# A change to a kernel

A Trainium2 kernel in raw Bass. Each change is traced through the code before it is run; then its result is given, and at the end why.

## The inputs

From the reference program:

~~~python
D_MODEL = 1024
BATCH = 1
SEQ = 1024
DEPTH = 1
DEC_BATCH = 1
DEC_SEQ = 512
PAST_LEN = 128
D_MIX = D_MODEL
D_RWKV = D_MIX // 2
RWKV_HEAD = 64
RWKV_HEADS = D_RWKV // RWKV_HEAD
D_HGRN = D_MIX - D_RWKV
HGRN_HEAD = 128
HGRN_HEADS = D_HGRN // HGRN_HEAD
DECAY_LORA = 64
AAA_LORA = 64
GATE_LORA = 128
HGRN_CHUNK = 32
N_GROUPS = 4
EXPERTS_PER_GROUP = 8
N_EXPERTS = N_GROUPS * EXPERTS_PER_GROUP
TOP_K_IN_GROUP = 2
D_EXPERT = 512
MOE_BLOCK = 128
NORM_EPS = 1e-6
HGRN_NORM_EPS = 1e-5
LNX_EPS = RWKV_HEAD * 1e-5
C_R = 0
C_K = C_R + D_RWKV
C_V = C_K + D_RWKV
C_WD = C_V + D_RWKV
C_AD = C_WD + 2 * DECAY_LORA
C_GD = C_AD + 2 * AAA_LORA
C_RWKV_END = C_GD + GATE_LORA
C_Q = C_RWKV_END
C_F = C_Q + D_HGRN
C_I = C_F + 2 * D_HGRN
C_G = C_I + D_HGRN
D_IN = C_G + D_HGRN
kernel_name = "hymba_rwkv7_hgrn2_hmoe_encoder"
~~~

The reference program's inputs, by name, type and shape:

~~~text
x_prompt: float32 [1, 1024, 1024]
x_sample: float32 [1, 512, 1024]
norm1_w: float32 [1, 1024]
w_in: float32 [1, 1024, 4480]
mu_shift: float32 [1, 1920]
rwkv_w0: float32 [1, 2, 512]
rwkv_w2: float32 [1, 2, 64, 512]
rwkv_a0: float32 [1, 2, 512]
rwkv_a2: float32 [1, 2, 64, 512]
rwkv_g2: float32 [1, 128, 512]
rwkv_k_k: float32 [1, 512]
rwkv_k_a: float32 [1, 512]
rwkv_r_k: float32 [1, 8, 64]
rwkv_lnx_w: float32 [1, 512]
rwkv_lnx_b: float32 [1, 512]
hgrn_lb: float32 [2, 2, 512]
hgrn_gnorm_w: float32 [1, 128]
w_out: float32 [1, 1024, 1024]
norm2_w: float32 [1, 1024]
router_group_w: float32 [1, 1024, 4]
router_group_b: float32 [1, 4]
router_expert_w: float32 [1, 1024, 32]
router_expert_b: float32 [1, 32]
moe_w_gate: float32 [1, 32, 1024, 512]
moe_w_up: float32 [1, 32, 1024, 512]
moe_w_down: float32 [1, 32, 512, 1024]
final_norm_w: float32 [1024]
~~~

## The kernel

This version passes the check below. Parts that the changes do not touch are left out, as marked.

~~~python
from contextlib import ExitStack
import numpy as np
import concourse.bass as bass
from concourse import mybir
F32 = mybir.dt.float32
I32 = mybir.dt.int32
U32 = mybir.dt.uint32
ALU = mybir.AluOpType
ACT = mybir.ActivationFunctionType
AX_X = mybir.AxisListType.X
P = 128
D = 1024
KT = D // P
SEQ_P, SEQ_S = 1024, 512
T = SEQ_P + SEQ_S
SPAN = 512
SPANS = T // SPAN
TILES = T // P
# ... lines 19 to 23 left out
CW = SPAN // CH
# ... lines 25 to 29 left out
NG, EG, NE, DE = 4, 8, 32, 512
KD = DE // P
NBLK = 2 * T // P + NE - 1
# ... lines 33 to 41 left out
FINISHED = [t for c in range(TILES) for t in sorted({c, mirror(c)}) if max(t, mirror(t)) == c]
# ... lines 43 to 48 left out
    last = SEQ_P // CH - 1
    return last - c if c <= last else last + CHUNKS - c
WAY = (slice(None), slice(None, None, -1))
class Marks:
    def __init__(self, sem, names, base=0):
        self.sem, self.names, self.base, self.k = sem, names.split(), base, 0
    def inc(self, name):
        assert self.names[self.k] == name, (self.names[self.k], name)
        self.k = (self.k + 1) % len(self.names)
        return self.sem, 1
    def ago(self, name, step, back):
        return None if isinstance(step, int) and step < back else self.at(name, step - back)
    def at(self, name, step):
        return self.sem, step * len(self.names) + (self.base + self.names.index(name) + 1)
class Bank:
    def __init__(self, made, read):
        self.made, self.read, self.use = made, read, {}
# ... lines 66 to 73 left out
class Kernel:
    def __init__(self, nc, args, outs, upto):
        self.nc, self.a, self.outs, self.upto = nc, args, outs, upto
        self.ctx = ExitStack()
        self.spent = []
    def sem(self, name):
        handle = self.nc.alloc_semaphore(name)
        self.spent.append(handle)
        return handle
    def dram(self, name, shape, dt=F32):
        return self.nc.dram_tensor(name, shape, dt, kind="Internal").ap()
    def build(self):
        nc = self.nc
        with self.ctx:
# ... lines 88 to 92 left out
            self.pool_turn = self.nc.alloc_semaphore("pool_turn")
# ... lines 94 to 107 left out
            with ExitStack() as hctx:
                self.hT = hctx.enter_context(nc.sbuf_tensor("hT", [P, KT, T], F32))
# ... lines 110 to 114 left out
                    self.h_w_loaded = [nc.alloc_semaphore(f"h_w_loaded{q}") for q in range(3)]
                    if self.upto >= 2:
                        self.norm_and_project_rwkv()
                    spent, self.spent = self.spent, []
                    if self.upto >= 4:
                        self.mix_rwkv_project_hgrn(spent)
# ... lines 121 to 127 stand in the diff
            self.wg, self.wu, self.wd = [weight("wg0", [P, KT, DE])], [weight("wu0", [P, KT, DE])], [weight("wd0", [P, KD, D])]
            self.wg.append(weight("wg1", [P, KT, DE]))
            self.wg_loaded, self.wu_loaded, self.wd_loaded = ([self.sem(f"e_{n}_loaded{u}") for u in range(2)]
                                                              for n in ("wg", "wu", "wd"))
            if self.upto >= 5:
                self.mix_hgrn_project_out()
            self.e_slots = sb("e_slots", [P, NBLK + 4, 3], U32)
            self.e_tok = sb("e_tok", [P, NBLK + 4, 12], U32)
            self.e_quarter = sb("e_quarter", [P, 4], U32)
            self.e_row = sb("e_row", [P, 4], U32)
            self.e_idx = [sb(f"e_idx{u}", [P, 4], U32) for u in range(2)]
# ... lines 139 to 170 left out
    def waits(self, eng, *waits):
        for w in waits:
            if w is not None:
                eng.wait_ge(*w)
# ... lines 175 to 178 left out
    def store_tokens(self, eng, dst, src, s, cols, sem):
# ... lines 180 to 183 left out
        for q in range(P // CH):
            first = step_of(s * CW + q)
            rows = by_step[:, first - (CW - P // CH):first + 1:P // CH][:, ::-1]
            eng.dma_start(rows, tiles[q * CH:(q + 1) * CH]).then_inc(sem, 16)
    def make_constants(self, pool, made):
        nc = self.nc
        nc.gpsimd.memset(self.ident[:], 0.0).then_inc(made, 1)
        nc.gpsimd.memset(self.headsum[:], 1.0).then_inc(made, 1)
        nc.gpsimd.memset(self.centre[:], -1.0 / RH).then_inc(made, 1)
        pool.wait_ge(made, 3)
        nc.gpsimd.affine_select(out=self.ident[:], in_=self.ident[:], compare_op=ALU.not_equal, fill=1.0,
                                base=0, pattern=[[-1, P]], channel_multiplier=1).then_inc(made, 1)
        nc.gpsimd.affine_select(out=self.headsum[:, 0:RH], in_=self.headsum[:, 0:RH], compare_op=ALU.is_gt,
                                fill=0.0, base=RH, pattern=[[0, RH]], channel_multiplier=-1).then_inc(made, 1)
        nc.gpsimd.affine_select(out=self.headsum[:, RH:], in_=self.headsum[:, RH:], compare_op=ALU.is_ge,
                                fill=0.0, base=-RH, pattern=[[0, RH]], channel_multiplier=1).then_inc(made, 1)
# ... lines 200 to 204 left out
        nc.gpsimd.affine_select(out=self.centre[:], in_=self.centre[:], compare_op=ALU.not_equal, fill=1.0 - 1.0 / RH,
                                base=0, pattern=[[-1, P]], channel_multiplier=1).then_inc(made, 1)
    def norm_and_project_rwkv(self):
# ... lines 208 to 210 left out
        at = [s * SPAN if s < SEQ_P // SPAN else s * SPAN + 2 for s in range(SPANS)]
        W = T + 2
        with ExitStack() as ctx:
            sb = lambda n, s, dt=F32: ctx.enter_context(nc.sbuf_tensor(n, s, dt))
            psum = lambda n: ctx.enter_context(nc.psum_tensor(n, [P, SPAN], F32))
# ... lines 216 to 225 left out
            RING, RING_S = 6, 4
# ... lines 227 to 242 left out
            x, junk = [spans[:, u * D:(u + 1) * D] for u in range(RING)], spans[:, RING * D:]
            xs = [w[:].rearrange("p c k -> p (c k)") for w in (*kbst, *arst)]
            pt = [four[:, 2 * u:2 * u + 2].rearrange("p h n -> p (h n)") for u in range(2)]
            ss, rs, nw = sb("n_ss", [P, TILES]), sb("n_rs", [P, TILES]), sb("n_w", [P, KT])
            x_loaded = [self.sem(f"n_x_loaded{u}") for u in range(RING)]
# ... lines 248 to 251 left out
            scaled_by = [Marks(self.sem(f"n_scaled{u}"), "scaled") for u in range(2)]
            dve_n = Marks(self.sem("n_dve_inverse"), "meansq inverse")
# ... lines 254 to 258 left out
            scaled = lambda t: scaled_by[t % 2].at("scaled", t // 2)
# ... lines 260 to 290 left out
            with nc.Block() as block:
# ... lines 292 to 398 left out
                def _(eng):
# ... lines 400 to 436 left out
                    def aux_a(j, s, u):
# ... lines 438 to 441 left out
                        def by_row_half(name, i, src):
                            made = {}
# ... lines 444 to 518 left out
                def _(eng):
                    def squares(t):
                        self.waits(eng, (x_loaded[t % RING], (t // RING + 1) * 16), act_q.ago("squares", t, 1))
                        nc.scalar.activation(junk, x[t % RING], ACT.Square, accum_out=ss[:, t:t + 1]
                                             ).then_inc(*act_q.inc("squares"))
                    def normed(t):
                        if t + 1 < TILES:
                            squares(t + 1)
                        self.waits(eng, dve_n.at("meansq", t))
                        nc.scalar.activation(rs[:, t:t + 1], rs[:, t:t + 1], ACT.Sqrt).then_inc(*act_r.inc("root"))
                        if t % 2 == 0:
                            self.waits(eng, dve_n.at("inverse", t), pe_t.ago("transposed", t, RING_S))
                            nc.scalar.activation(xs[t % RING_S], x[t % RING], ACT.Copy, scale=rs[:, t:t + 1]
                                                 ).then_inc(*scaled_by[0].inc("scaled"))
# ... lines 533 to 540 left out
                    def norm_sq(v):
                        if v < NORMS:
                            j, s = divmod(v, SPANS)
                            self.waits(eng, dve_mix.at("mixed0", j + 1), pe_norm.ago("turned", v, 1))
                            nc.scalar.activation(ksq[:], mixed[(j + 1) % 2][0][:, at[s]:at[s] + SPAN], ACT.Square,
                                                 scale=k_k[:, j:j + 1]).then_inc(*act_norm.inc("sq"))
# ... lines 547 to 784 left out
    def mix_rwkv_project_hgrn(self, spent):
# ... lines 786 to 789 left out
        RING = 4
# ... lines 791 to 1277 left out
                    def scaled(m, s):
                        d, u = m % 2, (3 * m + s) % 2
                        self.waits(eng, act_e.at(f"ek{s}", m))
                        nc.vector.tensor_tensor(kqst[u][:, 1, WAY[d]], split(qs[:, span(s)]), kqst[u][:, 1, WAY[d]], ALU.mult
                                                ).then_inc(*dve_q.inc(f"Q{s}"))
                        nc.vector.tensor_tensor(kqst[u][:, 0, WAY[d]], split(kf[m % 2][:, span(s)]), kqst[u][:, 0, WAY[d]],
                                                ALU.mult).then_inc(*dve_q.inc(f"K{s}"))
# ... lines 1285 to 1376 left out
        self.token = [sb(f"q_token{k}", [P, TILES, 3], U32) for k in range(2)]
        self.gate = [token[:, :, 2].bitcast(F32) for token in self.token]
        self.cleared = self.sem("q_cleared")
        self.gd, self.ge, self.gcand, self.goh = (sb("q_" + n, [P, NT, NG]) for n in ("gd", "ge", "gcand", "goh"))
        self.gmax, self.gmin, self.gsum, self.pg, self.inv, self.m1, self.m2, self.diff, self.e2, self.lowest = (
            sb("q_" + n, [P, NT]) for n in ("gmax", "gmin", "gsum", "pg", "inv", "m1", "m2", "diff", "e2", "lowest"))
# ... lines 1383 to 1387 left out
        self.before = [sb(f"q_before{u}", [P, NT, NE]) for u in range(2)]
# ... lines 1389 to 1478 left out
        v.tensor_scalar(self.inv[:], self.e2[:], 1.0, None, ALU.add).then_inc(*dve.inc("add"))
# ... lines 1480 to 1498 left out
    def scatter(self, eng, g):
        self.waits(eng, self.dve_q.at("g2", g), self.dve_q.at("dest1", g), (self.cleared, 16 * NUNIT // P))
        for t in FINISHED[2 * g:2 * g + 2]:
            for k in range(2):
                self.nc.gpsimd.indirect_dma_start(
                    self.slots, bass.IndirectOffsetOnAxis(ap=self.dest[k][:, t:t + 1], axis=0), self.token[k][:, t], None
                ).then_inc(self.scattered, 16)
    def mix_hgrn_project_out(self):
# ... lines 1507 to 1512 left out
        ITEMS = PAIRS * SPANS
        UNITS = ITEMS + TILES
        LAST_PAIR = TILES // 2 - 1
        RING_B, RING_G, RING_X = 2, 2, 3
        EARLY = 6
        with ExitStack() as ctx:
# ... lines 1519 to 1635 left out
                def late(name, n, cost, *more):
                    if 0 <= n < TILES:
                        out.append((name, (n,) + more, cost, 0))
# ... lines 1639 to 1730 left out
            with nc.Block() as block:
# ... lines 1732 to 1759 left out
                        nc.gpsimd.tensor_tensor(rwkv(k), rwkv(k), by_k(ob[u][:]), ALU.add).then_inc(*pool_sum.inc("sum"))
# ... lines 1761 to 1767 left out
                def _(sp):
# ... lines 1769 to 1778 left out
                    def load_y(k):
                        if k >= ITEMS:
                            return
                        u, rows = k % RING_B, self.ytok[:, tile(FINISHED[k])]
# ... lines 1783 to 1846 left out
                    def r_next(k):
# ... lines 1848 to 1852 left out
                        elif k == KY:
                            self.waits(sp, self.index.at("unused", 0))
                            rows = self.slots.rearrange("(p k) o -> p k o", p=P)
# ... lines 1856 to 1874 left out
                def _(eng):
# ... lines 1876 to 1936 left out
                    def half(n, h, part):
                        begun = PAIRS if n < EARLY else 0
# ... lines 1939 to 1966 left out
                def _(eng):
# ... lines 1968 to 1970 left out
                    def out(c, d):
                        t, second = goes_to(c, d)
                        if not second:
                            self.waits(eng, bank_o.full(("o", c, d)),
                                       dve_x.at("x1", FIRST_OUT.index(t)) if t in FIRST_OUT else None)
                            rows = hgrn(t)
                            if d:
                                rows = rows.rearrange("p j (c k) -> p j c k", k=CH)[:, :, ::-1]
# ... lines 1979 to 2000 left out
                    def n_wide(k):
                        if is_r(k):
                            self.waits(eng, bank_x.full(("wide", k)), (scales_loaded, 16 * 3))
                            for i in range(PAIRS):
                                last = nc.scalar.activation(rwkv(k)[:, i], ps_x[:, i * P:(i + 1) * P], ACT.Identity,
                                                            scale=lnw[:, i:i + 1], bias=lnb[:, i:i + 1])
# ... lines 2007 to 2011 left out
                    def x1(n):
# ... lines 2013 to 2017 left out
                        nc.scalar.activation(by_k(work[n % RING_X][:]), self.x1_of(FINISHED[n]), ACT.Square,
                                             accum_out=ss[:, n:n + 1]).then_inc(*act_t.inc("sq"))
# ... lines 2020 to 2028 left out
                def _(eng):
# ... lines 2030 to 2083 left out
                    def out(c, d):
                        t, second = goes_to(c, d)
                        if second:
                            self.waits(eng, bank_o.full(("o", c, d)), bank_o.done(("o", mirror(c), 1 - d)))
                            rows = hgrn(t)
                            if d:
                                rows = rows.rearrange("p j (c k) -> p j c k", k=CH)[:, :, ::-1]
# ... lines 2091 to 2107 left out
                    def n_inv(k):
# ... lines 2109 to 2111 left out
                        if is_r(k):
                            self.waits(eng, dve_inv.at("inv", k), bank_x.full(("wide", k - 2)))
                            by_pair = lambda ap: ap.rearrange("p (pos w) i n -> p w i pos n", w=2)
                            for w, name in enumerate(("even", "odd")):
                                out = wide[k % 2][:].rearrange("p (i w h n) -> p w i h n", i=2, w=2, h=2)[:, w]
                                rows, inv = (by_pair(ap)[:, w, :, WAY[w]] for ap in (by_head(rwkv(k)), each_head(r)))
                                nc.vector.tensor_tensor(out, rows, inv, ALU.mult).then_inc(*dve_norm.inc(name))
# ... lines 2119 to 2124 left out
                    def n_wide(k):
                        if not is_r(k):
                            u, rows = k % RING_G, hgrn(FINISHED[k - ITEMS])
# ... lines 2128 to 2132 left out
                            nc.vector.tensor_tensor(rows, rows, by_k(gt[u][:]), ALU.mult).then_inc(*dve_h.inc("gated"))
                    def x1(n):
                        u = n % RING_X
                        if n < EARLY:
                            self.waits(eng, pe_out.at("out", n), pool_x.at("high", n))
                            nc.vector.tensor_tensor(rwkv(n), by_k(ps_out[:, 0:SPAN]), rwkv(n), ALU.add)
                            nc.vector.tensor_tensor(hgrn(FINISHED[n]), by_k(ps_out[:, SPAN:]), upper(n), ALU.add
                                                    ).then_inc(*dve_x.inc("x1"))
                            return
                        self.waits(eng, pe_out.at("out", n), (x_loaded[u], (n // RING_X + 1) * 16))
                        nc.vector.tensor_tensor(self.x1_of(FINISHED[n]), by_k(ps_out[:]), by_k(work[u][:]), ALU.add
                                                ).then_inc(*dve_x.inc("x1"))
                    def msq(n):
                        self.waits(eng, act_t.at("sq", n))
                        nc.vector.tensor_scalar(rq[:, n:n + 1], ss[:, n:n + 1], 1.0 / D, EPS_2, ALU.mult, ALU.add
                                                ).then_inc(*dve_t.inc("meansq"))
                    def h2n(n):
                        self.waits(eng, act_t.at("root", n))
                        nc.vector.reciprocal(rq[:, n:n + 1], rq[:, n:n + 1]).then_inc(*dve_t.inc("inv"))
                        self.waits(eng, dve_t.at("inv", n))
# ... lines 2153 to 2166 left out
    def route(self):
        nc = self.nc
        G = TILES // 2 - 1
        NJ = (T - 1) // P
        with ExitStack() as ctx:
            sb = lambda n, s, dt=F32: ctx.enter_context(nc.sbuf_tensor("q_" + n, s, dt))
            part_i, even_i, limit_i = sb("part_i", [P, 1], I32), sb("even_i", [P, NBLK // 2], I32), sb("limit_i", [P, NJ], I32)
            part, even, limit = sb("part", [P, 1]), sb("even", [P, NBLK // 2]), sb("limit", [P, NJ])
            ones = sb("ones", [P, NE])
            over = sb("over", [P, NE, NJ])
            nb, end, past, skip = (sb(n, [P, NE]) for n in ("nb", "end", "past", "skip"))
            which, begun_at, unit_f, rounds_f = (sb(n, [P, 1]) for n in ("which", "begun_at", "unit_f", "rounds_f"))
            begun = sb("begun", [P, NBLK // 2])
            table = sb("table", [P, 2, CH])
            ps_rank = ctx.enter_context(nc.psum_tensor("q_ps_rank", [P, 2 * P], F32))
            ps_count = ctx.enter_context(nc.psum_tensor("q_ps_count", [P, NE], F32))
            ps_table = ctx.enter_context(nc.psum_tensor("q_ps_table", [P, 2 * P], F32))
# ... lines 2184 to 2190 stand in the diff
                @block.gpsimd
                def _(eng):
                    for q in range(4):
                        nc.gpsimd.memset(self.e_quarter[CH * q:CH * q + CH], q).then_inc(self.e_quarters, 1)
                    self.waits(eng, (self.e_quarters, 4))
                    nc.gpsimd.iota(part_i[:], [[0, 1]], base=0, channel_multiplier=1)
                    nc.gpsimd.iota(even_i[:], [[2, NBLK // 2]], base=0, channel_multiplier=0)
                    nc.gpsimd.iota(limit_i[:], [[P, NJ]], base=P, channel_multiplier=0).then_inc(*pool.inc("limits"))
                    self.scatter(eng, G)
# ... lines 2200 to 2210 left out
                def _(eng):
# ... lines 2212 to 2219 left out
                    last.then_inc(*pe.inc("table"))
                @block.vector
                def _(eng):
# ... lines 2223 to 2228 left out
                    v.tensor_copy(part[:], part_i[:]).then_inc(*dve.inc("part"))
# ... lines 2230 to 2235 left out
                    v.tensor_tensor(over[:], ps_count[:].unsqueeze(2).broadcast_to((P, NE, NJ)),
                                    limit[:].unsqueeze(1).broadcast_to((P, NE, NJ)), ALU.is_gt).then_inc(*dve.inc("over"))
# ... lines 2238 to 2244 left out
                    v.tensor_scalar(past[:], end[:], part[:, 0:1], None, ALU.is_le).then_inc(*dve.inc("past"))
                    after("past")
                    v.tensor_reduce(which[:], past[:], AX_X, ALU.add).then_inc(*dve.inc("which"))
# ... lines 2248 to 2250 left out
                    v.scalar_tensor_tensor(unit_f[:], which[:], float(T // P), part[:], ALU.mult, ALU.add
                                           ).then_inc(*dve.inc("unit"))
                    after("unit")
                    v.tensor_tensor(unit_f[:], unit_f[:], begun_at[:], ALU.subtract).then_inc(*dve.inc("unit1"))
                    v.tensor_scalar(which[:], which[:], float(NE - 1), None, ALU.min).then_inc(*dve.inc("last"))
                    after("last", "unit1")
                    v.tensor_scalar(table[:, 0], ones[:], which[:, 0:1], None, ALU.mult).then_inc(*dve.inc("table0"))
                    v.tensor_scalar(table[:, 1], ones[:], unit_f[:, 0:1], None, ALU.mult).then_inc(*dve.inc("table1"))
                    self.waits(eng, pe.at("table", 0))
                    v.tensor_copy(self.expert[0:CH], ps_table[0:CH, 0:NBLK]).then_inc(*dve.inc("expert"))
                    v.tensor_copy(self.unit[0:CH], ps_table[0:CH, P:P + NBLK + 4]).then_inc(*dve.inc("unit_i"))
                    v.tensor_scalar(begun[:], even[:], end[:, NE - 1:NE], None, ALU.is_lt).then_inc(*dve.inc("begun"))
# ... lines 2263 to 2269 stand in the diff
    def load_up(self, sp, e, u):
        src = self.a["moe_w_up"][0].rearrange("e (p c) n -> (e p) c n", c=KT)[bass.ds(e * P, P)]
        sp.dma_start(self.wu[u][:], src).then_inc(self.wu_loaded[u], 16)
    def load_down(self, sp, e, u):
        src = self.a["moe_w_down"][0].rearrange("e (c p) n -> p (e c) n", p=P)[:, bass.ds(e * KD, KD)]
        sp.dma_start(self.wd[u][:], src).then_inc(self.wd_loaded[u], 16)
    def by_unit(self):
        return self.slots.rearrange("(b p) o -> b p o", p=P)
    def unit_of(self, eng, b):
        return eng.value_load(self.unit[0:1, b], min_val=0, max_val=NUNIT - 1)
    def load_slots(self, eng, b, unit):
        src = self.slots.rearrange("(b j g) k -> b g j k", j=CH, g=4)[bass.ds(unit, 1)]
# ... lines 2282 to 2287 left out
    def gather(self, eng, b, u, at):
        self.nc.gpsimd.tensor_copy(self.e_row[:].unsqueeze(1), self.e_tok[:, at, 0:12:3]).then_inc(self.e_row_made, 1)
        self.waits(eng, (self.e_row_made, b + 1))
        eng.sem_inc(self.pool_turn, 1)
        self.nc.gpsimd.tensor_tensor(self.e_idx[u][:], self.e_row[:], self.e_quarter[:], ALU.add).then_inc(self.e_idx_made, 1)
        self.waits(eng, (self.e_idx_made, b + 1))
        for g in range(4):
            eng.sem_inc(self.pool_turn, 1)
# ... lines 2296 to 2299 left out
    def experts_and_final_norm(self):
        nc = self.nc
        with ExitStack() as ctx:
            sb = lambda n, s, dt=F32: ctx.enter_context(nc.sbuf_tensor("e_" + n, s, dt))
            psum = lambda n, w: ctx.enter_context(nc.psum_tensor("e_ps_" + n, [P, w], F32))
            wg, wu, wd = self.wg, self.wu, self.wd
            slots, x = self.e_slots, self.e_x
            row = [sb(f"row{u}", [P, 2], U32) for u in range(2)]
            gate = [r[:, 1:2].bitcast(F32) for r in row]
            xT, y = ([sb(f"{n}{u}", [P, D]) for u in range(2)] for n in ("xT", "y"))
# ... lines 2310 to 2337 stand in the diff
            dve_x = Marks(self.sem("e_dve_x"), "turned")
            down = lambda b: pe.at("late", b + 1)
            y_act, y_dve = (lambda b: act.at("y", b + 1)), (lambda b: dve.at("y", b + 1))
# ... lines 2341 to 2362 stand in the diff
                        self.hold_sp(sp, pe.at("up", half * 2 - 2))
                        self.load_up(sp, first, 0)
                        self.hold_sp(sp, pe.at("gate", half * 2 - 1))
                        self.load_gate(sp, second, 1)
                        self.hold_sp(sp, down(half * 2 - 2))
                        self.load_down(sp, first, 0)
                        self.hold_sp(sp, pe.at("up", half * 2 - 1))
                        self.load_up(sp, second, 1)
# ... lines 2371 to 2377 stand in the diff
                        self.waits(sp, dve_n.at("out", t))
                        row = t * P if t * P < SEQ_P else t * P - SEQ_P
                        sp.dma_start(self.outs[int(t * P >= SEQ_P)][0, row:row + P], rows[t]).then_inc(out_stored, 16)
                    sp.wait_ge(out_stored, TILES * 16)
                @block.gpsimd
                def _(eng):
# ... lines 2384 to 2390 stand in the diff
                            self.load_tokens(eng, slice(b, b + 1), self.unit_of(eng, slice(b, b + 1)), tok_loaded)
                        for b in range(4):
                            self.load_slots(eng, slice(b, b + 1), self.unit_of(eng, slice(b, b + 1)))
                        self.waits(eng, dve_x.at("turned", 0), (tok_loaded, 48))
                        self.gather(eng, 2, 0, slice(2, 3))
                        def freed(u, half):
                            self.waits(eng, (y_stored[u], half * 16))
                            eng.sem_inc(y_free, 1)
                        def scatter(b, u):
                            self.waits(eng, (row_made, b + 1), y_act(b), y_dve(b))
                            eng.sem_inc(self.pool_turn, 1)
                            nc.gpsimd.indirect_dma_start(
# ... lines 2403 to 2414 stand in the diff
                            unit = self.unit_of(eng, bass.ds(b + 4, 1))
                            self.load_tokens(eng, bass.ds(b + 4, 1), unit, tok_loaded)
# ... lines 2417 to 2427 stand in the diff
                def _(eng):
                    eng.sem_inc(pe.sem, 6)
                    def wide(b, u, half, name):
                        w, ps, loaded = {"gate": (wg, ps_g, self.wg_loaded), "up": (wu, ps_u, self.wu_loaded)}[name]
                        self.hold_pe(eng, (loaded[u], half * 16 + 16))
                        for q in range(KD):
                            for c in range(KT):
# ... lines 2435 to 2447 stand in the diff
                        gate = wide(b, u, half, "gate")
                        if isinstance(b, int) and b == 0:
                            gate.then_inc(pe.sem, 2)
                            pe.inc("gate"), pe.inc("late")
                        else:
                            gate.then_inc(*pe.inc("gate"))
# ... lines 2454 to 2468 stand in the diff
                    eng.sem_inc(act.sem, 2)
                    def scaled(b, u):
                        self.waits(eng, down(b), (y_free, b + 1), (row_made, b + 1))
                        return nc.scalar.activation(y[u][:, 0:512], ps_y[:, 0:512], ACT.Copy, scale=gate[u])
                    def body(b, u, half):
                        self.waits(eng, pe.at("gate", b), dve.at("hid", b - 1))
                        made = nc.scalar.activation(silu[:], ps_g, ACT.Silu)
                        if isinstance(b, int) and b == 0:
                            made.then_inc(act.sem, 2)
                            act.inc("silu"), act.inc("y")
# ... lines 2479 to 2500 stand in the diff
                                            x[u][:].rearrange("p g (i c) -> p g c i", c=KT)).then_inc(*dve_x.inc("turned"))
                    turn(0, 0, 0)
                    def scaled(b, u):
                        self.waits(eng, down(b), (y_free, b + 1), (row_made, b + 1))
                        return nc.vector.tensor_scalar(y[u][:, 512:], ps_y[:, 512:], gate[u], None, ALU.mult)
                    def body(b, u, half):
                        turn(b + 1, 1 - u, half + u)
                        if not (isinstance(b, int) and b == 0):
                            scaled(b - 1, 1 - u).then_inc(*dve.inc("y"))
                        self.waits(eng, pe.at("up", b), act.at("silu", b), down(b - 2))
                        made = nc.vector.tensor_tensor(hid[u][:], ps_u, silu[:], ALU.mult)
                        if isinstance(b, int) and b == 0:
                            made.then_inc(dve.sem, 2)
# ... lines 2514 to 2539 stand in the diff
        "router_group_w", "router_group_b", "router_expert_w", "router_expert_b", "moe_w_gate", "moe_w_up",
        "moe_w_down", "final_norm_w"]
_OUTS = [(1, SEQ_P, D), (1, SEQ_S, D)]
def kernel(**inputs):
    import concourse.bacc as _bacc
# ... lines 2545 to 2552 left out
    outs = [nc.dram_tensor(f"out_{i}_dram", shape, F32, kind="ExternalOutput").ap() for i, shape in enumerate(_OUTS)]
# ... lines 2554 to 2556 left out
~~~

## The check

Each version is built for the chip and then run in the instruction-level simulator with its race detector on. The run must end, and the outputs must be finite and agree with the reference within bounds. A version can fail by a data race, a semaphore race, a deadlock, NaN or inf, wrong values, a read of memory that it has not written, or a refusal by the build. The simulator fills memory that was never written with NaN and refuses most reads of bytes that still belong to an earlier tile.

## Change 1, to the kernel above

~~~diff
--- before.py
+++ after.py
@@ -121,7 +121,7 @@
             self.dest = [sb(f"dest{k}", [P, TILES], U32) for k in range(2)]
             self.expert = sb("expert", [P, NBLK], I32)
             self.unit = sb("unit", [P, NBLK + 4], I32)
-            self.rounds = sb("rounds", [P, 1], I32)
+            self.ahead = sb("ahead", [P, 1], I32)
             self.routing_tiles(sb)
             self.y = sb("y", [P, 2 * PAIRS, T])
             weight = lambda n, s: sb("e_" + n, s)
@@ -2184,7 +2184,7 @@
             pool = Marks(self.sem("q_pool"), "limits")
             dve = Marks(self.sem("q_plan"), "part even limit ones over nb nb1 end past which skip begun_at unit unit1 last "
                         "table0 table1 expert unit_i "
-                        "begun rounds_f rounds")
+                        "begun rounds_f ahead")
             pos = Marks(self.sem("q_pos"), "pos")
             pe = Marks(self.sem("q_pe_plan"), "rank count table")
             with nc.Block() as block:
@@ -2263,7 +2263,7 @@
                     after("begun")
                     v.tensor_reduce(rounds_f[:], begun[:], AX_X, ALU.add).then_inc(*dve.inc("rounds_f"))
                     after("rounds_f")
-                    v.tensor_copy(self.rounds[:], rounds_f[:]).then_inc(*dve.inc("rounds"))
+                    v.tensor_scalar(self.ahead[:], rounds_f[:], 1.0, None, ALU.subtract).then_inc(*dve.inc("ahead"))
     def load_gate(self, sp, e, u):
         src = self.a["moe_w_gate"][0].rearrange("e (p c) n -> (e p) c n", c=KT)[bass.ds(e * P, P)]
         sp.dma_start(self.wg[u][:], src).then_inc(self.wg_loaded[u], 16)
@@ -2310,28 +2310,31 @@
             silu, hid = sb("silu", [P, DE]), [sb(f"hid{u}", [P, DE]) for u in range(2)]
             ps_gu, ps_y = psum("gu", 2 * DE), psum("y", D)
             ps_g, ps_u = ps_gu[:, 0:DE], ps_gu[:, DE:]
-            fw, token_at = sb("fw", [P, D]), sb("token_at", [P, T])
-            of_token = sb("of_token", [P, T])
-            last_token, eps = sb("last_token", [P, 1]), sb("eps", [P, 1])
-            ss, rq = sb("ss", [P, TILES]), sb("rq", [P, TILES])
+            fw, eps = sb("fw", [P, D]), sb("eps", [P, 1])
+            ss, rq = sb("ss", [P, TILES + 3]), sb("rq", [P, TILES + 2])
+            of_sample = [sb(f"of_sample{u}", [P, 1], U32) for u in range(2)]
+            late_rows = [x[u][:].rearrange("p g n -> p (g n)") for u in range(2)]
             rows = [self.y[:].rearrange("p a b -> p (a b)")[:, t * D:(t + 1) * D] for t in range(TILES)]
             junk = [wg[0][:].rearrange("p a b -> p (a b)")[:, u * D:(u + 1) * D] for u in range(2)]
-            ps_last = [psum("last0", D)[:], psum("last1", D)[:], ps_gu[:]]
             slots_loaded, tok_loaded = self.e_slots_loaded, self.e_tok_loaded
             row_made = self.sem("e_place_made")
             y_free = self.sem("e_y_free")
             x_loaded = self.e_x_loaded
             y_stored = [self.sem(f"e_y_stored{u}") for u in range(2)]
-            all_but_last_added = self.sem("c_all_but_last_added")
+            most_added = self.sem("c_most_added")
             fw_loaded = self.sem("c_fw_loaded")
             rows_loaded = [self.sem(f"c_rows_loaded{t}") for t in range(TILES)]
             out_stored = self.sem("c_out_stored")
             table = self.sem("c_table")
-            dve_last = Marks(self.sem("c_dve_last"), "token matched")
-            pe_last = Marks(self.sem("c_pe_last"), "product")
-            dve_sum = Marks(self.sem("c_dve_sum"), "sum")
+            late_loaded = [self.sem(f"c_late_loaded{u}") for u in range(2)]
+            late_stored = [self.sem(f"c_late_stored{u}") for u in range(2)]
+            sample_made = self.sem("c_sample_made")
             act_n = Marks(self.sem("c_act"), "sq root")
             dve_n = Marks(self.sem("c_dve_normed"), "inv out")
+            act_late = Marks(self.sem("c_act_late"), "sq0 root0 left right root1")
+            dve_late = Marks(self.sem("c_dve_late"), "inv0 out0 left right both inv1 out1")
+            pe_left = self.sem("c_pe_left")
+            AT = (3, 2, 7)
             pe = Marks(self.sem("e_pe"), "gate late up", base=6)
             act = Marks(self.sem("e_act"), "silu y", base=2)
             dve = Marks(self.sem("e_dve"), "y hid", base=2)
@@ -2341,22 +2344,22 @@
             def blocks(eng, body, last):
                 body(0, 0, 0)
                 body(1, 1, 0)
-                rounds = eng.value_load(self.rounds[0:1, 0:1], min_val=1, max_val=NBLK // 2)
-                with eng.Fori(1, rounds) as half:
+                ahead = eng.value_load(self.ahead[0:1, 0:1], min_val=NE // 2 - 1, max_val=NBLK // 2 - 1)
+                with eng.Fori(1, ahead) as half:
                     for u in range(2):
                         body(half * 2 + u, u, half)
-                last(rounds * 2, rounds)
+                last(ahead * 2, ahead)
             with nc.Block() as block:
                 @block.sync
                 def _(sp):
                     expert = lambda b: sp.value_load(self.expert[0:1, bass.ds(b, 1)], min_val=0, max_val=NE - 1)
-                    rounds = sp.value_load(self.rounds[0:1, 0:1], min_val=1, max_val=NBLK // 2)
+                    ahead = sp.value_load(self.ahead[0:1, 0:1], min_val=NE // 2 - 1, max_val=NBLK // 2 - 1)
                     second = expert(1)
                     self.waits(sp, (x_loaded[0], 64))
                     self.load_gate(sp, second, 1)
                     self.load_up(sp, second, 1)
                     self.load_down(sp, second, 1)
-                    with sp.Fori(1, rounds) as half:
+                    with sp.Fori(1, ahead + 1) as half:
                         first, second = expert(half * 2), expert(half * 2 + 1)
                         self.hold_sp(sp, pe.at("gate", half * 2 - 2))
                         self.load_gate(sp, first, 0)
@@ -2371,7 +2374,7 @@
                         self.hold_sp(sp, down(half * 2 - 1))
                         self.load_down(sp, second, 1)
                     sp.dma_start(fw[:], self.a["final_norm_w"].partition_broadcast(P)).then_inc(fw_loaded, 16)
-                    self.waits(sp, (all_but_last_added, 1))
+                    self.waits(sp, (most_added, 1))
                     for t in range(TILES):
                         sp.dma_start(rows[t], self.total[t * P:(t + 1) * P]).then_inc(rows_loaded[t], 16)
                     for t in range(TILES):
@@ -2384,7 +2387,6 @@
                     with nc.allow_non_contiguous_dma(reason="pairs of indices"):
                         eng.sem_inc(y_free, 2)
                         nc.gpsimd.memset(eps[:], 1e-6).then_inc(table, 1)
-                        nc.gpsimd.iota(of_token[:].bitcast(I32), [[1, T]], base=0, channel_multiplier=0).then_inc(table, 1)
                         self.waits(eng, (tok_loaded, 16))
                         self.gather(eng, 1, 1, slice(1, 2))
                         for b in range(2, 4):
@@ -2403,12 +2405,14 @@
                                 self.total, bass.IndirectOffsetOnAxis(ap=row[u][:, 0:1], axis=0), y[u][:], None,
                                 compute_op=ALU.add
                             ).then_inc(y_stored[u], 16)
+                        def places(b, u, loads):
+                            self.waits(eng, (slots_loaded, loads * 16))
+                            eng.sem_inc(self.pool_turn, 1)
+                            nc.gpsimd.tensor_copy(row[u][:].unsqueeze(1), slots[:, bass.ds(b, 1), 1:3]).then_inc(row_made, 1)
                         def body(b, u, half):
                             if not (isinstance(b, int) and b < 2):
                                 freed(u, half)
-                            self.waits(eng, (slots_loaded, b * 16 + 64))
-                            eng.sem_inc(self.pool_turn, 1)
-                            nc.gpsimd.tensor_copy(row[u][:].unsqueeze(1), slots[:, bass.ds(b, 1), 1:3]).then_inc(row_made, 1)
+                            places(b, u, b + 4)
                             self.waits(eng, dve_x.at("turned", b + 1), (tok_loaded, b * 16 + 48))
                             eng.sem_inc(self.pool_turn, 1)
                             self.gather(eng, b + 3, 1 - u, bass.ds(b + 3, 1))
@@ -2417,11 +2421,37 @@
                             self.load_slots(eng, bass.ds(b + 4, 1), unit)
                             if not (isinstance(b, int) and b == 0):
                                 scatter(b - 1, 1 - u)
-                        def last(n, rounds):
-                            self.waits(eng, (y_stored[0], rounds * 16))
-                            eng.sem_inc(all_but_last_added, 1)
-                            self.waits(eng, (x_loaded[0], rounds * 64 + 128), (x_loaded[1], rounds * 64 + 64),
-                                       (slots_loaded, rounds * 32 + 64), (tok_loaded, rounds * 32 + 48))
+                        def late_out(u):
+                            eng.sem_inc(self.pool_turn, 1)
+                            nc.gpsimd.indirect_dma_start(
+                                self.outs[0][0], bass.IndirectOffsetOnAxis(ap=row[u][:, 0:1], axis=0), late_rows[u], None,
+                                bounds_check=SEQ_P - 1, oob_is_err=False).then_inc(late_stored[u], 16)
+                            eng.sem_inc(self.pool_turn, 1)
+                            nc.gpsimd.indirect_dma_start(
+                                self.outs[1][0], bass.IndirectOffsetOnAxis(ap=of_sample[u][:, 0:1], axis=0), late_rows[u], None,
+                                bounds_check=SEQ_S - 1, oob_is_err=False).then_inc(late_stored[u], 16)
+                        def last(b, half):
+                            freed(0, half)
+                            places(b, 0, b + 4)
+                            scatter(b - 1, 1)
+                            freed(1, half)
+                            eng.sem_inc(most_added, 1)
+                            places(b + 1, 1, b + 4)
+                            for t in range(TILES):
+                                eng.wait_ge(rows_loaded[t], 16)
+                            scatter(b, 0)
+                            self.waits(eng, (x_loaded[0], half * 64 + 128), (x_loaded[1], half * 64 + 64),
+                                       (tok_loaded, b * 16 + 48), (y_stored[0], half * 16 + 16), dve_x.at("turned", b + 1))
+                            for u in range(2):
+                                eng.sem_inc(self.pool_turn, 1)
+                                nc.gpsimd.indirect_dma_start(
+                                    late_rows[u], None, self.total, bass.IndirectOffsetOnAxis(ap=row[u][:, 0:1], axis=0)
+                                ).then_inc(late_loaded[u], 16)
+                            self.waits(eng, (sample_made, 2), (out_stored, TILES * 16), dve_late.at("out0", 0))
+                            late_out(0)
+                            self.waits(eng, (late_stored[0], 32), dve_late.at("out1", 0))
+                            late_out(1)
+                            self.waits(eng, (late_stored[1], 32))
                             eng.sem_inc(self.pool_turn, 1)
                         blocks(eng, body, last)
                 @block.tensor
@@ -2435,13 +2465,15 @@
                                 last = nc.tensor.matmul(ps[:, q * P:(q + 1) * P], w[u][:, c, q * P:(q + 1) * P],
                                                         xT[u][:, c * P:(c + 1) * P], start=c == 0, stop=c == KT - 1)
                         return last
-                    def late(b, u, half):
+                    def late(b, u, half, left=None):
                         self.hold_pe(eng, dve.at("hid", b), y_act(b - 1), y_dve(b - 1), (self.wd_loaded[u], half * 16 + 16))
                         for n in range(2):
                             for q in range(KD):
                                 last = nc.tensor.matmul(ps_y[:, n * 512:(n + 1) * 512], hid[u][:, q * P:(q + 1) * P],
                                                         wd[u][:, q, n * 512:(n + 1) * 512],
                                                         start=q == 0, stop=q == KD - 1)
+                            if n == 0 and left is not None:
+                                last.then_inc(left, 1)
                         return last
                     def body(b, u, half):
                         self.hold_pe(eng, dve_x.at("turned", b), act.at("silu", b - 1))
@@ -2454,15 +2486,10 @@
                             late(b - 1, 1 - u, half + u - 1).then_inc(*pe.inc("late"))
                         self.hold_pe(eng, dve.at("hid", b - 1))
                         wide(b, u, half, "up").then_inc(*pe.inc("up"))
-                    def last(n, rounds):
-                        late(n - 1, 1, rounds - 1).then_inc(pe.sem, 2)
-                        self.waits(eng, dve_last.at("matched", 0), y_act(n - 1), y_dve(n - 1))
-                        for t in range(TILES):
-                            self.waits(eng, dve_sum.ago("sum", t, 3))
-                            for h in range(2):
-                                made = nc.tensor.matmul(ps_last[t % 3][:, h * 512:(h + 1) * 512], of_token[:, t * P:(t + 1) * P],
-                                                        y[1][:, h * 512:(h + 1) * 512], start=True, stop=True)
-                            made.then_inc(*pe_last.inc("product"))
+                    def last(b, half):
+                        for u in range(2):
+                            body(b + u, u, half)
+                        late(b + 1, 1, half, pe_left).then_inc(pe.sem, 2)
                     blocks(eng, body, last)
                 @block.scalar
                 def _(eng):
@@ -2479,22 +2506,41 @@
                         else:
                             made.then_inc(*act.inc("silu"))
                             scaled(b - 1, 1 - u).then_inc(*act.inc("y"))
-                    def last(n, rounds):
-                        scaled(n - 1, 1).then_inc(act.sem, 2)
-                        self.waits(eng, (table, 2))
-                        for t in range(TILES):
-                            self.waits(eng, dve_sum.at("sum", t), act_n.ago("sq", t, 2))
-                            nc.scalar.activation(junk[t % 2], rows[t], ACT.Square, accum_out=ss[:, t:t + 1]
-                                                 ).then_inc(*act_n.inc("sq"))
-                            self.waits(eng, act_n.at("sq", t))
-                            nc.scalar.activation(rq[:, t:t + 1], ss[:, t:t + 1], ACT.Sqrt, scale=1.0 / D, bias=eps[:, 0:1]
-                                                 ).then_inc(*act_n.inc("root"))
+                    def squares(t):
+                        self.waits(eng, (rows_loaded[t], 16), act_n.ago("sq", t, 2))
+                        nc.scalar.activation(junk[t % 2], rows[t], ACT.Square, accum_out=ss[:, t:t + 1]
+                                             ).then_inc(*act_n.inc("sq"))
+                        self.waits(eng, act_n.at("sq", t))
+                        nc.scalar.activation(rq[:, t:t + 1], ss[:, t:t + 1], ACT.Sqrt, scale=1.0 / D, bias=eps[:, 0:1]
+                                             ).then_inc(*act_n.inc("root"))
+                    def last(b, half):
+                        body(b, 0, half)
+                        self.waits(eng, pe.at("gate", b + 1), dve.at("hid", b))
+                        nc.scalar.activation(silu[:], ps_g, ACT.Silu).then_inc(*act.inc("silu"))
+                        self.waits(eng, (table, 1))
+                        for t in range(AT[0]):
+                            squares(t)
+                        scaled(b, 0).then_inc(*act.inc("y"))
+                        for t in range(AT[0], TILES):
+                            squares(t)
+                        self.waits(eng, (late_loaded[0], 16), act_n.at("sq", TILES - 2))
+                        nc.scalar.activation(junk[0], late_rows[0], ACT.Square, accum_out=ss[:, TILES:TILES + 1]
+                                             ).then_inc(*act_late.inc("sq0"))
+                        self.waits(eng, act_late.at("sq0", 0))
+                        nc.scalar.activation(rq[:, TILES:TILES + 1], ss[:, TILES:TILES + 1], ACT.Sqrt, scale=1.0 / D,
+                                             bias=eps[:, 0:1]).then_inc(*act_late.inc("root0"))
+                        for h, name in enumerate(("left", "right")):
+                            self.waits(eng, dve_late.at(name, 0), act_n.at("sq", TILES - 1))
+                            nc.scalar.activation(junk[1][:, h * 512:(h + 1) * 512], late_rows[1][:, h * 512:(h + 1) * 512],
+                                                 ACT.Square, accum_out=ss[:, TILES + 1 + h:TILES + 2 + h]
+                                                 ).then_inc(*act_late.inc(name))
+                        self.waits(eng, dve_late.at("both", 0))
+                        nc.scalar.activation(rq[:, TILES + 1:TILES + 2], rq[:, TILES + 1:TILES + 2], ACT.Sqrt, scale=1.0 / D,
+                                             bias=eps[:, 0:1]).then_inc(*act_late.inc("root1"))
                     blocks(eng, body, last)
                 @block.vector
                 def _(eng):
                     eng.sem_inc(dve.sem, 2)
-                    self.waits(eng, (table, 2))
-                    nc.vector.tensor_copy(token_at[:], of_token[:].bitcast(I32)).then_inc(table, 1)
                     def turn(b, u, half):
                         self.waits(eng, (x_loaded[u], half * 64 + 64), pe.at("up", b - 2))
                         nc.vector.transpose(xT[u][:].rearrange("p (c g j) -> p g c j", g=4, j=CH),
@@ -2514,26 +2560,49 @@
                             dve.inc("y"), dve.inc("hid")
                         else:
                             made.then_inc(*dve.inc("hid"))
-                    def last(n, rounds):
-                        self.waits(eng, (row_made, n), (table, 3))
-                        nc.vector.tensor_copy(last_token[:], row[1][:, 0:1]).then_inc(*dve_last.inc("token"))
-                        self.waits(eng, dve_last.at("token", 0))
-                        nc.vector.tensor_scalar(of_token[:], token_at[:], last_token[:, 0:1], None, ALU.is_equal
-                                                ).then_inc(*dve_last.inc("matched"))
-                        scaled(n - 1, 1).then_inc(dve.sem, 1)
+                    def normed(t):
+                        self.waits(eng, act_n.at("root", t))
+                        nc.vector.reciprocal(rq[:, t:t + 1], rq[:, t:t + 1]).then_inc(*dve_n.inc("inv"))
+                        self.waits(eng, dve_n.at("inv", t))
+                        nc.vector.scalar_tensor_tensor(rows[t], rows[t], rq[:, t:t + 1], fw[:], ALU.mult, ALU.mult
+                                                       ).then_inc(*dve_n.inc("out"))
+                    def last(b, half):
+                        body(b, 0, half)
                         self.waits(eng, (fw_loaded, 16))
-                        def normed(t):
-                            self.waits(eng, act_n.at("root", t))
-                            nc.vector.reciprocal(rq[:, t:t + 1], rq[:, t:t + 1]).then_inc(*dve_n.inc("inv"))
-                            self.waits(eng, dve_n.at("inv", t))
-                            nc.vector.scalar_tensor_tensor(rows[t], rows[t], rq[:, t:t + 1], fw[:], ALU.mult, ALU.mult
-                                                           ).then_inc(*dve_n.inc("out"))
-                        for t in range(TILES):
-                            self.waits(eng, (rows_loaded[t], 16), pe_last.at("product", t))
-                            nc.vector.tensor_tensor(rows[t], rows[t], ps_last[t % 3], ALU.add).then_inc(*dve_sum.inc("sum"))
-                            if t:
-                                normed(t - 1)
-                        normed(TILES - 1)
+                        for t in range(AT[1]):
+                            normed(t)
+                        scaled(b, 0).then_inc(*dve.inc("y"))
+                        for t in range(AT[1], AT[2]):
+                            normed(t)
+                        self.waits(eng, pe.at("up", b + 1), act.at("silu", b + 1), down(b - 1))
+                        nc.vector.tensor_tensor(hid[1][:], ps_u, silu[:], ALU.mult).then_inc(*dve.inc("hid"))
+                        self.waits(eng, (row_made, b + 2))
+                        for u in range(2):
+                            nc.vector.tensor_scalar(of_sample[u][:], row[u][:, 0:1], SEQ_P, None, ALU.bitwise_xor
+                                                    ).then_inc(sample_made, 1)
+                        for t in range(AT[2], TILES):
+                            normed(t)
+                        r = rq[:, TILES:TILES + 1]
+                        self.waits(eng, act_late.at("root0", 0))
+                        nc.vector.reciprocal(r, r).then_inc(*dve_late.inc("inv0"))
+                        self.waits(eng, dve_late.at("inv0", 0))
+                        nc.vector.scalar_tensor_tensor(late_rows[0], late_rows[0], r, fw[:], ALU.mult, ALU.mult
+                                                       ).then_inc(*dve_late.inc("out0"))
+                        self.waits(eng, (late_loaded[1], 16), (row_made, b + 2))
+                        for h, name in enumerate(("left", "right")):
+                            self.waits(eng, down(b + 1) if h else (pe_left, 1))
+                            part = late_rows[1][:, h * 512:(h + 1) * 512]
+                            nc.vector.scalar_tensor_tensor(part, ps_y[:, h * 512:(h + 1) * 512], gate[1], part, ALU.mult, ALU.add
+                                                           ).then_inc(*dve_late.inc(name))
+                        r = rq[:, TILES + 1:TILES + 2]
+                        self.waits(eng, act_late.at("right", 0))
+                        nc.vector.tensor_tensor(r, ss[:, TILES + 1:TILES + 2], ss[:, TILES + 2:TILES + 3], ALU.add
+                                                ).then_inc(*dve_late.inc("both"))
+                        self.waits(eng, act_late.at("root1", 0))
+                        nc.vector.reciprocal(r, r).then_inc(*dve_late.inc("inv1"))
+                        self.waits(eng, dve_late.at("inv1", 0))
+                        nc.vector.scalar_tensor_tensor(late_rows[1], late_rows[1], r, fw[:], ALU.mult, ALU.mult
+                                                       ).then_inc(*dve_late.inc("out1"))
                     blocks(eng, body, last)
 _INS = ["x_prompt", "x_sample", "norm1_w", "w_in", "mu_shift", "rwkv_w0", "rwkv_w2", "rwkv_a0", "rwkv_a2", "rwkv_g2",
         "rwkv_k_k", "rwkv_k_a", "rwkv_r_k", "rwkv_lnx_w", "rwkv_lnx_b", "hgrn_lb", "hgrn_gnorm_w", "w_out", "norm2_w",
~~~

### Trace

1. Diff in order.
   - `self.rounds` becomes `self.ahead`, an I32 [P,1]. The plan's last mark is renamed, and a `tensor_scalar` subtracts 1.
   - The `token_at`/`of_token`/`last_token` buffers and `ps_last` go. `of_sample`, `late_rows` (views of `x[u]`), wider `ss`/`rq`, new semaphores and the Marks `act_late`/`dve_late` arrive.
   - `blocks` loops to `ahead`, and `last` now covers two blocks. SP loops to `ahead + 1`.
   - GpSimd loses the iota, gains `places` and `late_out`, and has a new `last`.
   - PE `late` gets `left`. PE, ACT and DVE each get a new `last`.

2. Trip counts. `NBLK` = 24+31 = 55, rounded up to 56, and `NBLK // 2` = 28. `begun` counts even indices below `end`, so rounds R is at most 28. Write B = 2R, so ahead = R-1. Bodies run 0, 1, then 2..2R-3; `last(ahead*2, ahead)` takes b = B-2 and B-1. SP's `Fori(1, ahead + 1)` reaches half = R-1, so every weight is loaded. The upper bound `NBLK // 2 - 1` = 27 fits. The lower bound 15 needs R >= 16, that is at least 32 blocks. The mark names `over nb nb1` and limits starting at 128 suggest one block per expert at least, but those lines are left out.

3. GpSimd DMA counts. Body b loads block b+4 and gathers b+3, so bodies 0..B-3 gather up to block B. Even gathers 0..B number R+1, which gives 64(R+1) = half*64+128. Odd gathers 1..B-1 give 64R = half*64+64. Tokens come to 48+16(B-2) = b*16+48. Slots come to 64+16(B-2) = (b+4)*16, and both `places` calls wait exactly that. All of these are reachable totals with nothing left in flight.

4. Is `row` or `y` reused too early? `freed(0, half)` waits for `ahead` even scatters (0..B-4), the last issued in body B-3. `places(b, 0, ...)` therefore overwrites a free `row[0]`. `scatter(b - 1, 1)` sends B-3, and `freed(1, half)` waits for odd 1..B-3, again `ahead` of them, before `places(b + 1, 1, ...)`. `y_free` after `freed(0, half)` is 2+(B-4)+1 = B-1, the value `scaled(b, 0)` needs. The orders hold.

5. Does `total` race? `most_added` comes after all scatters through B-3 have landed. SP then reads `total`. GpSimd waits all `rows_loaded` before `scatter(b, 0)`, and `(y_stored[0], half * 16 + 16)` before gathering back. Adds and reads are separated by completion counts, as the Trainium skill's DMA page asks.

6. `late_rows` alias `x`. The extra gather of block B has landed in `x[0]` by the `x_loaded` wait. Turns run 0..B-1, since DVE `last` calls `body(b, 0, half)`, which turns B-1. `dve_x.at("turned", b + 1)` is B, so both readers are done.

7. PE marks. `body(b)`, `body(b+1)`, then `late(b+1, 1, half, pe_left)`. After up(b+1) the semaphore is 3(b+2)+6; +2 gives `at("late", b+2)`, which is `down(b + 1)`. `late` waits `wd_loaded[1]` at ahead*16+16, supplied by SP's last trip. The left half is one 2 KiB bank and the right half another, so DVE's read after `pe_left` misses the bank PE is writing.

8. ACT and DVE order. ACT: silu(b), y(b-1), silu(b+1), three `squares`, y(b), the rest. This keeps the cycle "silu y". DVE: y(b-1), hid(b), two `normed`, y(b), five `normed`, hid(b+1). This keeps "y hid". Is there a cycle? The rows depend on y(b-1) only. `normed(0..1)` need roots 0..1, which ACT makes before y(b). y(b) needs late(b) in PE body(b+1), which needs silu(b) and hid(b). `normed(3..6)` need ACT past y(b), which does not wait on DVE's hid(b+1). late(b+1) needs hid(b+1). No loop closes.

9. Buffers of that tail. `junk` lies in `wg[0]`, last read by gate(b); ACT has waited `pe.at("gate", b + 1)`. `hid[1]` waits `down(b - 1)`. `silu` is rewritten after hid(b). `junk[0]` waits sq 10 and `junk[1]` waits sq 11, matching t % 2. `ss` columns 12..14 and `rq` columns 12, 13 fit their widths.

10. `act_late` order sq0 root0 left right root1 and `dve_late` order inv0 out0 left right both inv1 out1 match the code. Each wait names an earlier event on the other engine, and root0 needs only gathers that GpSimd issues without waiting for either.

11. Are the values right? Tokens in B-2 or B-1 get a stale row from SP, overwritten later because GpSimd waits `(out_stored, TILES * 16)`. What of a token in both blocks, experts 30 and 31 for instance? `late_rows[0]` lacks B-1's part, but `late_rows[1]` is `total` after scatter(b) plus `gate[1]` times `ps_y`, and `late_out(1)` waits `(late_stored[0], 32)`. The complete value is written last.

12. Index split. Tokens 0..1023 pass `SEQ_P - 1`, and XOR 1024 sends them to 1024..2047, beyond 511. Tokens 1024..1535 fail the first and map to 0..511. A pad of 1536 maps to 512 and is dropped by both. XOR with an integer immediate on U32 is raw-bit mode on VectorE, which that Trainium skill page allows. `of_sample` waits `(row_made, b + 2)` and `late_out` waits `(sample_made, 2)`.

13. Pads: would pad rows spoil real rows? The pad value is in left-out lines. The duplicate rule for accumulating scatters makes a real-token pad unlikely in the passing kernel. A spare row of `total` must also be finite for the late gather; its initialization is not printed. Such a value would stay within its own partition and not be stored.

14. Legality. `scalar_tensor_tensor` takes one PSUM tensor, one SBUF tensor and a pointer scalar. GpSimd touches only SBUF and DRAM. `ahead` is a small exact integer cast on write. SBUF shrinks by two [P,T] buffers, and PSUM loses four banks. The removed `table` counts 2 and 3 lose their waiters together; `(table, 1)` matches the one memset.

15. Forecast. No printed line yields a failure. The riskiest new access is the overwrite of the outputs by `late_out` and the gather into `x`; `(out_stored, TILES * 16)` and the `x_loaded`/`turned` waits close them. What remains is the unseen pad row and the lower bound on `ahead`. A pass is expected.

Verdict before the run: it passes the check (chance of passing: 75 in 100).

### Result

The version failed with a data race.

~~~text
RaceCondition: Single-core race (core 0)
READ(e_row1) without proper synchronization with prior op WRITE(e_row1) which is Pool instruction #502, but this READ is only synchronized with Pool instructions through #500.
Prior Instruction I-22672 :  PL TensorCopy out=[dt.uint32@e_row1_set:[[2, 128], [1, 2]]] in=[dt.uint32@e_slots_set:R[Pool_tmp_22681][[180, 128], [1, 2]]]  update:S[e_place_made]++1
Current Instruction I-22734 :  PL DMACopy out=[dt.float32@e_x1_set:[[1024, 128], [1, 1024]]] in=[dt.float32@total_set:[[1024, 1664], [1, 1024]], dt.uint32@e_row1_set:[[2, 128], [1, 1]], R[Pool_last_index_22732]] queue=qPoolDynamic mode=Copy oob_is_err=True cce_op=AluOpType.bypass single_packet=False ant_dge_precooked=False  update:S[c_late_loaded1]+=16
~~~

## Trying a fix

The read of `e_row1` is the offset operand of the late gather: the message's current instruction writes `e_x1` from `total` and increments `c_late_loaded1`. The prior write is the Pool `tensor_copy` in `places(b + 1, 1, b + 4)`, Pool instruction #502; the synchronization seen reaches only #500.

Bodies 0 to `b - 1` make `b` increments of `row_made`; the two `places` calls in `last` make `b + 1` and `b + 2`. GpSimd's last such wait is `(row_made, b + 1)` in `scatter(b, 0)`, which covers `row[0]` only. Issue order does not complete the copy before the DMA reads it. The new gather loop lacks `(row_made, b + 2)`. Adding it to the wait just before the loop covers both gathers and the later `late_out(1)`; waiting inside `places` would change every body.

~~~diff
--- before.py
+++ after.py
@@ -2442,5 +2442,6 @@
                             scatter(b, 0)
                             self.waits(eng, (x_loaded[0], half * 64 + 128), (x_loaded[1], half * 64 + 64),
-                                       (tok_loaded, b * 16 + 48), (y_stored[0], half * 16 + 16), dve_x.at("turned", b + 1))
+                                       (tok_loaded, b * 16 + 48), (y_stored[0], half * 16 + 16), dve_x.at("turned", b + 1),
+                                       (row_made, b + 2))
                             for u in range(2):
                                 eng.sem_inc(self.pool_turn, 1)
~~~

The final `row_made` count is exactly `b + 2`, and both copies precede the new wait on GpSimd, so it is reachable and makes `row[1]` complete before either late gather. It uses no buffer, semaphore or added increment. The remaining risk is a second fault in the tail that this race hid: the bounds-checked stores, the XOR indices, or the unseen pad row. A pass is likely. Chance of passing: 83 in 100.

The patched version passed the check.

The run confirms that `(row_made, b + 2)` closes the reported race and that no fault hidden behind it fails the check; the patched version was not run on a chip. The patch cures the fault: the wait reaches the copy's own count before the offsets are read. It only holds Pool until a copy it issued earlier is done, and gives up no part of the change. `late_out(1)` needed no mending, since its `sample_made` wait already follows DVE's `(row_made, b + 2)`.

## Why change 1 failed

The deciding rule: issue order on Pool does not complete a copy before a later Pool DMA reads it, so that read needs a wait or an explicit drain that covers the copy; the Trainium skill's GPSIMD page says it for one case: consecutive Pool instructions are no barrier between Q7 cores, and reading partitions another core wrote needs a wait on the producer's semaphore. Before the change, `scatter` was the only Pool DMA that read `row`, and its own `(row_made, b + 1)` protected it. All eight cores write the 128 partitions of the index copy, and a pair of them generates the gather's descriptors.

The trace in hindsight. Step 4 is right about reuse but leaves a gap: "The orders hold" rested on `row` being free before each overwrite. It never asked whether the new contents were complete before their next Pool read. Step 5 ordered `total` but not the index operand of the gather, and step 6 settled only the destination `late_rows`. Step 15 then closed the gather with "the `x_loaded`/`turned` waits", which say nothing about `row[1]`. Its "No printed line yields a failure" is therefore false.

The printed code showed it: `scatter` waits for `row_made` before using `row[u]`, and DVE `last` waits `(row_made, b + 2)` before reading both rows, while the gather had no such wait for the second copy.

Step 12 quoted `sample_made`, which does cover `late_out` but comes after the gather. The counts in steps 3, 4 and 7 recount correctly. Step 10 is inexact, without bearing on the failure: ACT and DVE also wait on their own marks, as in `act_late.at("sq0", 0)`, and the gathers come after `scatter(b, 0)`, which waits for `y_act(b)` and `y_dve(b)`. Those events are earlier, so no loop closes.

To carry over. When a change adds a Pool instruction that reads what an earlier Pool instruction wrote, as with the index tile of an indirect DMA, do not take issue order for completion of the write. Check that a wait, made on Pool or passed on through another engine, or an explicit drain on Pool covers that write, not only the copy before it.
